# Plane-wise layout for the split hidden activations, and merged token-half instructions in the move, split, transpose and residual helpers

A Trainium2 kernel in raw Bass, reviewed for correctness before it was run.

## The reference

~~~python
import math
import jax, jax.numpy as jnp
from jax import lax
import numpy as np
D_MODEL = 2048
BATCH = 1
SEQ = 256
DEPTH = 1
MIX_WIDTH = D_MODEL
DIFF_WIDTH = MIX_WIDTH // 2
SB_WIDTH = MIX_WIDTH - DIFF_WIDTH
DIFF_HEADS = 4
DIFF_QK_DIM = DIFF_WIDTH // (2 * DIFF_HEADS)
DIFF_V_DIM = 2 * DIFF_QK_DIM
SB_HEADS = 8
SB_HEAD_DIM = SB_WIDTH // SB_HEADS
D_FF = ((8 * D_MODEL // 3 + 255) // 256) * 256
ROPE_THETA = 500000.0
ROPE_DIM = DIFF_QK_DIM // 4
Q_BLOCK = 128
EPS = 1e-5
DIFF_QK_COLS = DIFF_HEADS * DIFF_QK_DIM
DIFF_V_COLS = DIFF_HEADS * DIFF_V_DIM
IN_COLS = 4 * DIFF_QK_COLS + DIFF_V_COLS + 3 * SB_WIDTH
kernel_name = "hybrid_diffattn_stickbreaking_macaron"
def _rmsnorm(x, g):
    xf = x.astype(jnp.float32)
    y = xf * lax.rsqrt(jnp.mean(xf * xf, axis=-1, keepdims=True) + EPS)
    return (y * g.astype(jnp.float32)).astype(x.dtype)
def _swiglu(x, w_gate, w_up, w_down):
    return (jax.nn.silu(x @ w_gate) * (x @ w_up)) @ w_down
def _rope_tables(seq):
    pos = jnp.arange(seq, dtype=jnp.float32)
    inv_freq = ROPE_THETA ** (-jnp.arange(0, ROPE_DIM, 2, dtype=jnp.float32) / ROPE_DIM)
    ang = pos[:, None] * inv_freq[None, :]
    return jnp.cos(ang)[None, :, None, :], jnp.sin(ang)[None, :, None, :]
def _partial_rope(x, cos, sin):
    xf = x.astype(jnp.float32)
    half = ROPE_DIM // 2
    x1, x2, rest = xf[..., :half], xf[..., half:ROPE_DIM], xf[..., ROPE_DIM:]
    out = jnp.concatenate([x1 * cos - x2 * sin, x2 * cos + x1 * sin, rest], axis=-1)
    return out.astype(x.dtype)
def _softmax_map(q, k, mask, t0, t1):
    s = jnp.einsum('bqhd,bkhd->bhqk', q[:, t0:t1], k[:, :t1]).astype(jnp.float32) * (DIFF_QK_DIM ** -0.5)
    return jax.nn.softmax(jnp.where(mask, s, -jnp.inf), axis=-1)
def _diff_attention(q1, q2, k1, k2, v, lam):
    seq = q1.shape[1]
    vf = v.astype(jnp.float32)
    outs = []
    for i in range(seq // Q_BLOCK):
        t0, t1 = i * Q_BLOCK, (i + 1) * Q_BLOCK
        mask = jnp.arange(t0, t1)[:, None] >= jnp.arange(t1)[None, :]
        w = _softmax_map(q1, k1, mask, t0, t1) - lam * _softmax_map(q2, k2, mask, t0, t1)
        outs.append(jnp.einsum('bhqk,bkhd->bqhd', w, vf[:, :t1]))
    return jnp.concatenate(outs, axis=1)
def _stick_breaking(q, k, v):
    seq = q.shape[1]
    vf = v.astype(jnp.float32)
    scale = SB_HEAD_DIM ** -0.5
    outs = []
    for i in range(seq // Q_BLOCK):
        t0, t1 = i * Q_BLOCK, (i + 1) * Q_BLOCK
        mask = jnp.arange(t0, t1)[:, None] > jnp.arange(t1)[None, :]
        z = jnp.einsum('bqhd,bkhd->bhqk', q[:, t0:t1], k[:, :t1]).astype(jnp.float32) * scale
        log_1m_beta = jnp.where(mask, jax.nn.log_sigmoid(-z), 0.0)
        tail = lax.cumsum(log_1m_beta, axis=3, reverse=True) - log_1m_beta
        a = jnp.where(mask, jnp.exp(jax.nn.log_sigmoid(z) + tail), 0.0)
        outs.append(jnp.einsum('bhqk,bkhd->bqhd', a, vf[:, :t1]))
    return jnp.concatenate(outs, axis=1)
def setup_inputs(seed: int = 0) -> dict:
    key = jax.random.key(seed)
    ks = jax.random.split(key, 24)
    f32 = jnp.float32
    nrm = lambda k, shape, s: jax.random.normal(k, shape, f32) * s
    gain = lambda k, n: 1.0 + 0.01 * jax.random.normal(k, (DEPTH, n), f32)
    return {
        "x": jax.random.normal(ks[0], (BATCH, SEQ, D_MODEL), f32),
        "ffn1_norm": gain(ks[1], D_MODEL),
        "ffn1_w_gate": nrm(ks[2], (DEPTH, D_MODEL, D_FF), D_MODEL ** -0.5),
        "ffn1_w_up": nrm(ks[3], (DEPTH, D_MODEL, D_FF), D_MODEL ** -0.5),
        "ffn1_w_down": nrm(ks[4], (DEPTH, D_FF, D_MODEL), D_FF ** -0.5),
        "mix_norm": gain(ks[5], D_MODEL),
        "w_in": nrm(ks[6], (DEPTH, D_MODEL, IN_COLS), D_MODEL ** -0.5),
        "q_norm": gain(ks[7], DIFF_QK_DIM),
        "k_norm": gain(ks[8], DIFF_QK_DIM),
        "lambda_q1": nrm(ks[9], (DEPTH, DIFF_QK_DIM), 0.1),
        "lambda_k1": nrm(ks[10], (DEPTH, DIFF_QK_DIM), 0.1),
        "lambda_q2": nrm(ks[11], (DEPTH, DIFF_QK_DIM), 0.1),
        "lambda_k2": nrm(ks[12], (DEPTH, DIFF_QK_DIM), 0.1),
        "subln": gain(ks[13], DIFF_V_DIM),
        "w_out": nrm(ks[14], (DEPTH, MIX_WIDTH, D_MODEL), MIX_WIDTH ** -0.5),
        "ffn2_norm": gain(ks[15], D_MODEL),
        "ffn2_w_gate": nrm(ks[16], (DEPTH, D_MODEL, D_FF), D_MODEL ** -0.5),
        "ffn2_w_up": nrm(ks[17], (DEPTH, D_MODEL, D_FF), D_MODEL ** -0.5),
        "ffn2_w_down": nrm(ks[18], (DEPTH, D_FF, D_MODEL), D_FF ** -0.5),
        "final_norm": gain(ks[19], D_MODEL),
    }
def reference(x, ffn1_norm, ffn1_w_gate, ffn1_w_up, ffn1_w_down, mix_norm, w_in, q_norm, k_norm,
              lambda_q1, lambda_k1, lambda_q2, lambda_k2, subln, w_out,
              ffn2_norm, ffn2_w_gate, ffn2_w_up, ffn2_w_down, final_norm):
    b, s, _ = x.shape
    cos, sin = _rope_tables(s)
    for l in range(DEPTH):
        x = x + 0.5 * _swiglu(_rmsnorm(x, ffn1_norm[l]), ffn1_w_gate[l], ffn1_w_up[l], ffn1_w_down[l])
        u = _rmsnorm(x, mix_norm[l]) @ w_in[l]
        c = np.cumsum([0, DIFF_QK_COLS, DIFF_QK_COLS, DIFF_QK_COLS, DIFF_QK_COLS,
                       DIFF_V_COLS, SB_WIDTH, SB_WIDTH, SB_WIDTH]).tolist()
        q1, q2, k1, k2, dv, sq, sk, sv = [u[..., c[i]:c[i + 1]] for i in range(8)]
        def prep(t, g):
            t = t.reshape(b, s, DIFF_HEADS, DIFF_QK_DIM)
            return _partial_rope(_rmsnorm(t, g), cos, sin)
        q1, q2 = prep(q1, q_norm[l]), prep(q2, q_norm[l])
        k1, k2 = prep(k1, k_norm[l]), prep(k2, k_norm[l])
        dv = dv.reshape(b, s, DIFF_HEADS, DIFF_V_DIM)
        lambda_init = 0.8 - 0.6 * math.exp(-0.3 * l)
        lam = (jnp.exp(jnp.sum(lambda_q1[l].astype(jnp.float32) * lambda_k1[l].astype(jnp.float32)))
               - jnp.exp(jnp.sum(lambda_q2[l].astype(jnp.float32) * lambda_k2[l].astype(jnp.float32)))
               + lambda_init)
        a_out = _diff_attention(q1, q2, k1, k2, dv, lam)
        a_out = _rmsnorm(a_out, subln[l]) * (1.0 - lambda_init)
        a_out = a_out.reshape(b, s, DIFF_WIDTH).astype(x.dtype)
        sq = sq.reshape(b, s, SB_HEADS, SB_HEAD_DIM)
        sk = sk.reshape(b, s, SB_HEADS, SB_HEAD_DIM)
        sv = sv.reshape(b, s, SB_HEADS, SB_HEAD_DIM)
        b_out = _stick_breaking(sq, sk, sv).reshape(b, s, SB_WIDTH).astype(x.dtype)
        x = x + jnp.concatenate([a_out, b_out], axis=-1) @ w_out[l]
        x = x + 0.5 * _swiglu(_rmsnorm(x, ffn2_norm[l]), ffn2_w_gate[l], ffn2_w_up[l], ffn2_w_down[l])
        x = _rmsnorm(x, final_norm[l])
    return x
_drawn_inputs = setup_inputs
def setup_inputs(seed=0):
    import zlib
    import numpy as np
    out = dict(_drawn_inputs(seed))
    spreads = {}
    factors = {'ffn1_norm': 8.0,
     'mix_norm': 5.838,
     'q_norm': 23.653,
     'k_norm': 23.969,
     'lambda_q1': 3.513,
     'subln': 64.0,
     'ffn2_norm': 44.51,
     'final_norm': 33.894,
     'lambda_q2': 6.841,
     'lambda_k2': 3.734}
    for name, (base, spread) in spreads.items():
        noise = np.random.default_rng([zlib.crc32(name.encode()), seed]).standard_normal(out[name].shape)
        drawn = base * np.exp(spread * noise) if base else spread * noise
        out[name] = __import__('jax').numpy.asarray(drawn.astype(out[name].dtype))
    for name, factor in factors.items():
        out[name] = (out[name] * factor).astype(out[name].dtype)
    return out
~~~

## The kernel before

This version passed the check below.

Parts that the change does not touch are left out, as marked.

~~~python
from contextlib import ExitStack
import concourse.bass as bass
from concourse import mybir
F32 = mybir.dt.float32
F32R = mybir.dt.float32r
ALU = mybir.AluOpType
ACT = mybir.ActivationFunctionType
AX_X = mybir.AxisListType.X
P = 128
STRIP = 256
EPS = 1e-5
LAMBDA_INIT = 0.2
NEG = -1e30
RAW_SLOTS = 4
SPLIT_SLOTS = 2
K_SLOT = 8
CONST_COLS = {"ones": 128, "ident": 128, "minus_half": 1, "tri": 128, "causal": 384, "strict": 128,
              "strict_neg": 128, "cos": 256, "sin": 256}
FIRST_CONSTS = 257
SEVEN_PAIRS = (12, 14)
SEVEN_JOBS = (("plain", 0), ("plain", 1), ("blocks", 2), ("blocks", 3), ("plain", 4), ("sums", 2), ("sums", 3),
              ("plain", 5), ("plain", 6), ("plain", 7), ("plain", 8), ("plain", 9))
SEVEN_FREED_BY = (-4, -3, -2, -1, 0, 1, 5, 6)
WIDE_SIDE = (0, 0, None, None, 1, 0, 1, 1)
WIDE_QUARTER = (1, 2, None, None, 1, 3, 2, 3)
WIDE_PAIRS = (0, 2)
PARAM_COLS = {"gain": 64, "q_norm": 1, "k_norm": 1, "q_swapped": 1, "k_swapped": 1, "subln": 2, "lambda": 4}
# ... lines 28 to 34 left out
def hybrid_layer(nc, x_t, params, consts, ffn1_gate, ffn1_up, ffn1_down, w_in, w_out,
                 ffn2_gate, ffn2_up, ffn2_down, out_t):
    D = w_out.shape[1]
    FF = ffn1_gate.shape[1]
    T = x_t.shape[2]
    KB = D // P
    NS = D // STRIP
    HALF_K = KB // 2
    assert T == 256 and KB == 16 and FF % (2 * STRIP) == 0
    SCALE = float(P) ** -0.5
# ... lines 45 to 95 left out
    QK = D // 4
    SBW = D // 2
# ... lines 98 to 111 left out
    WIDE = 12
# ... lines 113 to 117 left out
    for p, (a, b, c) in enumerate(((29, 31, 33), (34, 36, 38), (40, 42, 46), (44, 46, 48))):
        pe_steps += [(a, "sb_scores", p), (b, "sb_sums", p), (c, "sb_values", p)]
    rank = {"values": 0, "sb_values": 0, "qk_turn": 0}
    out_moves = {23: 0, 35: 1}
    out_read_at = {22: 0, 37: 1}
    pe_steps.sort(key=lambda e: (e[0], rank.get(e[1], 1)))
    bank_sets = {"lambda": "4", "x_turn": "67", "norm": "45", "norm_spread": "6", "scores": "4567", "turn": "45", "values": "67",
                 "sb_scores": "45", "sb_sums": "67", "sb_values": "45"}
    qk_bank = lambda n: 5 if n % 2 == 0 else 4
    banks_of = lambda step: str(qk_bank(step[1])) if step[0] == "qk_turn" else bank_sets[step[0]]
    order = [("norm", 0), ("x_turn", 0)] + [e[1:] for e in pe_steps]
    order += [("x_turn", 1), ("norm", NORM_FFN2), ("norm", NORM_FINAL), ("norm_spread", NORM_FINAL)]
    before = {}
    for n, step in enumerate(order):
        before[step] = {next(e for e in reversed(order[:n]) if b in banks_of(e))
                        for b in banks_of(step) if any(b in banks_of(e) for e in order[:n])}
    with ExitStack() as ctx:
        def sbuf(name, shape, dt=F32):
            return ctx.enter_context(nc.sbuf_tensor(name, [P, *shape], dt))
        def sem(name):
            return ctx.enter_context(nc.semaphore(name))
        x_res = sbuf("x_res", [NS, 2, T])
        x_split = sbuf("x_split", [NS, 2, 2, T], F32R)
        pair_sums = sbuf("pair_sums", [2, 4, 2, P], F32R)
        h_split = sbuf("h_split", [NS, 2, 2, T], F32R)
        w_raw = sbuf("w_raw", [RAW_SLOTS, K_SLOT * STRIP])
        w_split = sbuf("w_split", [SPLIT_SLOTS, 2, K_SLOT * STRIP], F32R)
        lo_sum = sbuf("lo_sum", [2, 2, T])
        strip_sum = sbuf("strip_sum", [2, 2, T])
        squares = sbuf("squares", [2, 2, T])
        square_sum = sbuf("square_sum", [2, T])
        mean_sq = sbuf("mean_sq", [4])
        rstd = sbuf("rstd", [T])
        rstd_tok = sbuf("rstd_tok", [2])
        const_at, const_n = columns(CONST_COLS)
        param_at, param_n = columns(PARAM_COLS)
        const_sb = sbuf("const_sb", [const_n])
        param_sb = sbuf("param_sb", [param_n])
        const = lambda name: const_sb[:, const_at[name][0]:const_at[name][1]]
        param = lambda name: param_sb[:, param_at[name][0]:param_at[name][1]]
        gain = param("gain").rearrange("p (n k) -> p n k", n=4)
        rope_tok = sbuf("rope_tok", [2, 2, 2, 32])
        rest_gain = sbuf("rest_gain", [2])
        eps_mean = sbuf("eps_mean", [2, 2])
        subln_gain = sbuf("subln_gain", [2])
        lam_in = sbuf("lam_in", [2])
        lam_exp = sbuf("lam_exp", [2])
        lam_diff = sbuf("lam_diff", [1])
        neg_lam = sbuf("neg_lam", [1])
        warm = sbuf("warm", [2])
        qk = sbuf("qk", [4, 2, T])
        v = sbuf("v", [2, 2, STRIP])
        prob = sbuf("prob", [4, 384])
        prob_t = sbuf("prob_t", [2, 384])
        head_out = sbuf("head_out", [2, 2, T])
        rope_gain = squares
        normed = sbuf("normed", [2, 2, T])
        diag = prob_t[:, 0, 0:2 * P].rearrange("p (b t) -> p b t", b=2)
        pair_parts = [[tile[:, m, :, :] for m in range(2)] for tile in (squares, strip_sum)]
        S2, S3, S4, S1 = range(4)
        seven_up = squares[:, :, :, :].rearrange("p t a n -> p t (a n)")
        silu_out = normed[:, :, :, :].rearrange("p t a n -> p t (a n)")
        h_blocks = h_split[:, :, :, :, :].rearrange("p (i s) k h t -> p i (s k) h t", s=2)
        turned_32 = head_out[:, :, :, :].rearrange("p a b n -> p (a b n)").rearrange("p (q b t j) -> p q b t j", q=4, b=4, t=2)
        hidden_moved = lo_sum[:, :, :, :].rearrange("p a b n -> p (a b n)").rearrange("p (a b t j) -> p a b t j", a=4, b=4, t=2)
        out_tok = qk[:, 2:4, :, :].rearrange("p a b n -> p (a b n)")
        out_moved = [hidden_moved, normed[:, :, :, :].rearrange("p a b n -> p (a b n)").rearrange("p (a b t j) -> p a b t j", a=4, b=4, t=2)]
        hidden_tok = strip_sum[:, :, :, :].rearrange("p t a n -> p t (a n)")
        turned_tables = sbuf("turned_tables", [2, 2, 2, 2, 32])
        turned_cos, turned_sin = turned_tables[:, 0, :, :, :, :], turned_tables[:, 1, :, :, :, :]
        pair_parts.append([turned_tables[:, :, :, :, :, :].rearrange("p c n b h d -> p (c n b h d)").rearrange("p (b n) -> p b n", b=2)])
        sum_weights = sbuf("sum_weights", [2, P], F32R)
        soft_split = pair_sums[:, :, :, :, :].rearrange("p m o a t -> p (m o a t)")[:, 0:1536].rearrange("p (a h n) -> p a h n", a=2, h=2)
        rope_32 = [prob_t[:, :, :].rearrange("p a n -> p (a n)")[:, 256 * n:256 * (n + 1)] for n in range(3)] + [prob[:, 3, 0:256]]
        head_sq = sbuf("head_sq", [2, 4])
        out_sq_sum = sbuf("out_sq_sum", [4])
        head_mean = sbuf("head_mean", [2, 4])
        head_rstd = sbuf("head_rstd", [2, 4])
        out_mean_sq = sbuf("out_mean_sq", [4])
        out_rstd = sbuf("out_rstd", [4])
        seg_max = sbuf("seg_max", [4, 3])
        neg_max = sbuf("neg_max", [4, 2])
        exp_sum = sbuf("exp_sum", [4, 2])
        inv_sum = sbuf("inv_sum", [4, 2])
        out_sq = prob[:, 0:3, :].rearrange("p a b -> p (a b)")[:, 0:1024].rearrange("p (h b d) -> p h b d", h=2, b=2)
        z = prob[:, 0:2, :]
        softplus = prob[:, 2:4, :]
# ... lines 205 to 210 left out
        psum = ctx.enter_context(nc.psum_tensor("psum", [P, 8, 512], F32))
        OUT_PARTS = ((3, 4), (4, 6), (6, 9), (9, 12), (12, 14), (14, 16))
        POOL_PART = (0, 3)
# ... lines 214 to 316 left out
        LAST_STRIP = phases[-1]["s0"] + NS - 1
        LO_CREDIT = 2 * RAW_SLOTS
        USED_CREDIT = SPLIT_SLOTS
        FREED_CREDIT = 2
# ... lines 321 to 375 left out
        def _(sp):
            moves = {}
            for ph in phases:
# ... lines 379 to 421 left out
                def move_turned(count, quarters=4):
                    sp.wait_ge(hidden_32, count)
                    for q in range(quarters):
                        for a in range(4):
                            sp.dma_start(hidden_moved[32 * q:32 * q + 32, a, :, :, :], turned_32[32 * a:32 * a + 32, q, :, :, :]).then_inc(
                                hidden_landed, 16)
                def move_out(p):
                    sp.wait_ge(out_32, p + 1)
                    for q in range(4):
                        for a in range(4):
                            sp.dma_start(out_moved[p][32 * q:32 * q + 32, a, :, :, :], turned_32[32 * a:32 * a + 32, q, :, :, :]).then_inc(
                                out_landed, 16)
                def group_chunks(i):
# ... lines 435 to 504 left out
            for n, (lo, hi) in enumerate(OUT_PARTS):
                if n % 2 == 0:
                    sp.wait_ge(out_ready, n + 1)
                    sp.dma_start(out_t[:, lo:hi, :], x_blocks[:, lo:hi, :]).then_inc(out_written, 16)
            sp.wait_ge(out_written, 16 * (len(OUT_PARTS) + 1))
        @block.gpsimd
        def _(pool):
# ... lines 512 to 532 left out
            norm_rstd(NORM_FINAL)
            pool.wait_ge(x_hi_made, 8 * NORM_FINAL + NS)
            pool.wait_ge(norm_ready, 2)
            lo, hi = POOL_PART
# ... lines 537 to 539 left out
        def _(act):
# ... lines 541 to 543 left out
            def hi_part(c, slot, kn, h):
                half = kn * STRIP // 2
                nc.scalar.activation(w_split[:, slot % 2, 0, h * half:(h + 1) * half],
                                     w_raw[:, slot, h * half:(h + 1) * half], ACT.Copy).then_inc(hi_made, 1)
            def hi_parts(c, turn, slot, kn):
                act.wait_ge(landed[slot], 16 * (turn + 1))
# ... lines 550 to 583 left out
            for k in range(4):
# ... lines 585 to 588 left out
                for w in range(2):
                    act.wait_ge(landed[w] if k == 3 else piece_landed[2 * k + w], 16)
                    cols = slice(2 * STRIP * k, 2 * STRIP * (k + 1))
                    nc.scalar.activation(w_split[:, w, 0, cols], w_raw[:, w, cols], ACT.Copy).then_inc(
                        *((hi_made, 4) if k == 3 and w else (entry_hi, 1)))
            def first_x(strips):
                for st in strips:
                    act.wait_ge(x_landed[st], 16)
                    x_hi_parts(st, 0)
            first_x((2, 3))
            act.wait_ge(half_landed, 16)
            act.wait_ge(half_used, used_value(0))
            hi_part(2, 2, HALF_K, 0)
            act.wait_ge(landed[2], 16)
            act.wait_ge(chunk_used, 3)
            hi_part(2, 2, HALF_K, 1)
            act.wait_ge(landed[3], 16)
            act.wait_ge(chunk_used, 4)
            for h in range(2):
                hi_part(3, 3, HALF_K, h)
            first_squares_of(range(4))
            nc.scalar.activation(warm[:, 0:1], param_sb[:, 0:1], ACT.Silu)
            def turned_high(part, i):
                act.wait_ge(hidden_turned, part + 1)
                nc.scalar.activation(h_blocks[:, i, :, 0, :], psum[:, 6:8, :].rearrange("p s (k t) -> p (s k) t", k=2),
                                     ACT.Copy).then_inc(hidden_hi, 1)
            def moved_high(moved, i):
                act.wait_ge(hidden_landed, 256 * moved)
                for t in range(2):
                    ins = nc.scalar.activation(h_blocks[:, i, :, 0, t * P:(t + 1) * P].rearrange("p b (a j) -> p b a j", a=4),
                                               hidden_moved[:, :, :, t, :].rearrange("p a b j -> p b a j"), ACT.Copy)
                ins.then_inc(hidden_hi, 1)
            def pair_high(build, m, place):
                act.wait_ge(pair_step, 5 * (2 * build + m + 1))
                nc.scalar.activation(pair_sums[:, m, :, 0, :], pair_parts[place][m].rearrange("p b (t n) -> p (b t) n", t=2),
                                     ACT.Copy).then_inc(pair_hi, 1)
            def seven_high(ph, i, n, kn, between=None):
                kind, raw = SEVEN_JOBS[n]
                c, slot = seven_base(ph, i) + n, raw % 4
                if kind == "sums":
                    act.wait_ge(weight_sums, weight_sums_value(ph, i, raw - 2) + 3)
                else:
                    act.wait_ge(landed[slot], 16 * (ph["s0"] // 2 + 2 * i + raw // 4 + 1))
                if kind == "blocks":
                    act.wait_ge(blocks_landed[raw - 2], 16 * (seven_count(ph, i) + 1))
                half = kn * STRIP // 2
                for part, used in (((0, half), half_used), (((3 * half // 2 if kind == "blocks" else half), 2 * half), chunk_used)):
                    if between and used is chunk_used:
                        between()
                    act.wait_ge(used, used_value(c - 2))
                    nc.scalar.activation(w_split[:, n % 2, 0, part[0]:part[1]], w_raw[:, slot, part[0]:part[1]], ACT.Copy).then_inc(hi_made, 1)
            def seven_group(ph, i, at_end):
                s, g = ph["s0"] + 4 * i, ph["g0"] + i
                def silu():
                    act.wait_ge(seven_step, seven_steps(ph, i) + 5)
                    for t in range(2):
                        ins = nc.scalar.activation(silu_out[:, t, :], silu_out[:, t, :], ACT.Silu, scale=rstd_tok[:, t:t + 1])
                    ins.then_inc(silu_done, 1)
                for n in range(10):
                    seven_high(ph, i, n + 2, ph["next_kn"] if at_end and n >= 8 else ph["kn"], silu if n == 7 else None)
                    if n == 3:
                        act.wait_ge(psum_freed, freed_value(s - 1))
                        nc.scalar.activation(silu_out[:, 0, :], psum[:, 4, :], ACT.Copy).then_inc(first_product, 1)
                    if n == 7 and not (isinstance(i, int) and i == 0):
                        moved_high(ph["moved"] + i, i - 1)
# ... lines 654 to 687 left out
            def seven_wide(ph):
                for w in range(2):
                    s = ph["s0"] + 4 * w
                    for n in range(10):
                        seven_high(ph, w, n + 2, ph["kn"])
                        if n == 3:
                            act.wait_ge(psum_freed, freed_value(s - 1))
                            nc.scalar.activation(silu_out[:, 0, :], psum[:, 4, :], ACT.Copy, scale=ph["factor"]).then_inc(first_product, 1)
                        if n == 4 and w == 0:
                            moved_high(ph["last_moved"], ph["groups"] - 1)
                        if n > 7 and w:
                            pair_high(ph["build"] + 1, n - 8, 1)
            def group_norm(ph, i):
                act.wait_ge(res_done, ph["r0"] + i + 1)
                for j in range(2):
                    square_and_hi(8 * ph["norm"] + 2 * i + j, 2 * i + j, j, ph["norm"], normed if i == 3 else squares)
            def group_high(ph, i):
                act.wait_ge(res_done, ph["r0"] + i + 1)
                for j in range(2):
                    x_hi_parts(2 * i + j, ph["norm"])
# ... lines 708 to 714 left out
            def move_last_quarter(count):
                act.wait_ge(hidden_32, count)
                for a in range(4):
                    act.dma_start(hidden_moved[96:128, a, :, :, :], turned_32[32 * a:32 * a + 32, 3, :, :, :]).then_inc(hidden_landed, 16)
            def wide(ph):
                for i in range(4):
# ... lines 721 to 735 left out
            def residual(ph):
                n = ph["norm"]
                def last_strip():
                    act.wait_ge(squares_added, 8 * n + NS - 1 + 2 * n)
                    for b in range(2):
                        act.wait_ge(last_added, b + 1)
                        nc.scalar.activation(squares[:, 1, b, :], x_res[:, NS - 1, b, :], ACT.Square).then_inc(last_squared, 1)
                    act.wait_ge(last_squared, 2)
                    for b in range(2):
# ... lines 745 to 747 left out
                def norm_part(strip, j):
                    act.wait_ge(res_done, ph["r0"] + strip + 1)
                    square_and_hi(8 * n + strip, strip, j, n)
                def body(i):
# ... lines 752 to 777 left out
            def sb_hi_parts(p):
                act.wait_ge(sb_values_done, p + 1)
                nc.scalar.activation(h_split[:, 4 + p, :, 0, :], psum[:, 4:6, 0:256], ACT.Copy).then_inc(sb_hi, 1)
            def mix(ph):
                after = {cc: [] for cc in range(48)}
# ... lines 783 to 808 left out
                def qk_gain(n):
                    act.wait_ge(qk_turned, n + 1)
                    kind = (n % 4) // 2
                    nc.scalar.activation(qk[:, n % 4, :, :], psum[:, qk_bank(n), :].rearrange("p (h t) -> p h t", h=2),
                                         ACT.Copy, scale=rest_gain[:, kind:kind + 1]).then_inc(qk_ready, 1)
                def exps(p, maps):
                    if (p, maps[0]) == (0, 0):
# ... lines 816 to 835 left out
                def turn_copy(p):
                    act.wait_ge(turned, p + 1)
                    nc.scalar.activation(prob_t[:, :, :], psum[:, 4:6, 0:384], ACT.Copy).then_inc(turn_copied, 1)
                def out_square(p):
                    act.wait_ge(values_done, p + 1)
# ... lines 841 to 853 left out
                def sb_logs(p):
# ... lines 855 to 857 left out
                    nc.scalar.activation(softplus, got, ACT.Abs, scale=SCALE).then_inc(sb_abs, 1)
                    nc.scalar.activation(z, got, ACT.Copy, scale=SCALE).then_inc(sb_z, 1)
                    act.wait_ge(sb_abs, p + 1)
                    nc.scalar.activation(softplus, softplus, ACT.Exp, scale=-1.0).then_inc(sb_log, 1)
                    act.wait_ge(sb_log, 2 * p + 1)
                    nc.scalar.activation(softplus, softplus, ACT.Ln, bias=1.0).then_inc(sb_log, 1)
                def sb_soft_high(p):
                    act.wait_ge(sb_soft, 2 * p + 2)
                    nc.scalar.activation(soft_split[:, 0, :, :], softplus, ACT.Copy).then_inc(sb_soft_hi, 1)
                def sb_exp(p):
                    act.wait_ge(sb_expo, 2 * p + 2)
# ... lines 869 to 923 left out
            for n, (lo, hi) in enumerate(OUT_PARTS):
                if n == 0:
                    act.wait_ge(norm_spread_done, 3)
                    nc.scalar.activation(rstd[:, :], psum[:, 7, 0:T], ACT.Copy).then_inc(norm_ready, 1)
                if n == 5:
                    act.wait_ge(pool_scaled, 1)
                    act.dma_start(out_t[:, slice(*POOL_PART), :], x_blocks[:, slice(*POOL_PART), :]).then_inc(out_written, 16)
                if n % 2 == 1:
                    act.wait_ge(out_ready, n + 1)
                    act.dma_start(out_t[:, lo:hi, :], x_blocks[:, lo:hi, :]).then_inc(out_written, 16)
        @block.vector
        def _(dve):
# ... lines 936 to 940 left out
            def lo_parts(c, slot, kn, halves=(0, 1)):
                half = kn * STRIP // 2
                for h in halves:
                    dve.wait_ge(hi_made, hi_value(c, h))
                    part = slice(h * half, (h + 1) * half)
                    nc.vector.tensor_tensor(w_split[:, slot % 2, 1, part], w_raw[:, slot, part],
                                            w_split[:, slot % 2, 0, part].bitcast(F32), ALU.subtract).then_inc(lo_made, 1)
            def add_halves(s, j):
                bank = 2 * j
# ... lines 950 to 999 left out
            for k in range(4):
                st, b = k // 2, k % 2
                dve.wait_ge(x_hi_made if b else entry_x_hi, st + 1)
                stt(x_split[:, st, b, 1, :], x_res[:, st, b, :], gain_by_strip[:, 0, st, b:b + 1],
                    x_split[:, st, b, 0, :].bitcast(F32), ALU.mult, ALU.subtract).then_inc(x_ready if b else entry_x_ready, 1)
                for w in range(2):
                    at_end = k == 3 and w == 1
                    dve.wait_ge(*((hi_made, 4) if at_end else (entry_hi, 2 * k + w + 1)))
                    cols = slice(2 * STRIP * k, 2 * STRIP * (k + 1))
                    nc.vector.tensor_tensor(w_split[:, w, 1, cols], w_raw[:, w, cols], w_split[:, w, 0, cols].bitcast(F32),
                                            ALU.subtract).then_inc(*((lo_made, 4) if at_end else (entry_lo, 1)))
            for st in (2, 3):
                x_lo_parts(st, st, 0)
# ... lines 1013 to 1033 left out
            def finish_lambda():
                dve.wait_ge(lam_exped, 1)
                nc.vector.tensor_tensor(lam_diff[:, :], lam_exp[:, 1:2], lam_exp[:, 0:1], ALU.subtract).then_inc(lam_ready, 1)
                dve.wait_ge(lam_ready, 2)
                nc.vector.tensor_scalar(neg_lam[:, :], lam_diff[:, :], -LAMBDA_INIT, None, ALU.add).then_inc(lam_ready, 1)
                dve.wait_ge(lam_ready, 3)
            def pair_of_sums(build, m, place):
                done = 5 * (2 * build + m)
                a, early, late = pair_parts[place][m], slice(0, P), slice(P, T)
                dve.wait_ge(pair_step, done + 1)
                nc.vector.tensor_tensor(a[:, 1, late], a[:, 0, late], a[:, 1, late], ALU.subtract).then_inc(pair_step, 1)
                dve.wait_ge(pair_step, done + 2)
                nc.vector.tensor_tensor(a[:, 0, late], a[:, 0, early], a[:, 0, late], ALU.subtract).then_inc(pair_step, 1)
                dve.wait_ge(pair_step, done + 3)
                nc.vector.tensor_tensor(a[:, 0, early], a[:, 1, late], a[:, 0, early], ALU.subtract).then_inc(pair_step, 1)
                dve.wait_ge(pair_step, done + 4)
                nc.vector.tensor_tensor(a[:, 1, early], a[:, 1, early], a[:, 0, early], ALU.add).then_inc(pair_step, 1)
# ... lines 1051 to 1060 left out
            def pair_low(build, m, place):
                dve.wait_ge(pair_hi, 2 * build + m + 1)
                nc.vector.tensor_tensor(pair_sums[:, m, :, 1, :], pair_parts[place][m].rearrange("p b (t n) -> p (b t) n", t=2),
                                        pair_sums[:, m, :, 0, :].bitcast(F32), ALU.subtract).then_inc(pair_ready, 1)
            def seven_low(ph, i, n, kn):
                kind, raw = SEVEN_JOBS[n]
                c, slot, half = seven_base(ph, i) + n, raw % 4, kn * STRIP // 2
                for h, part in enumerate((slice(0, half), slice(3 * half // 2 if kind == "blocks" else half, 2 * half))):
                    dve.wait_ge(hi_made, hi_value(c, h))
                    nc.vector.tensor_tensor(w_split[:, n % 2, 1, part], w_raw[:, slot, part], w_split[:, n % 2, 0, part].bitcast(F32),
                                            ALU.subtract).then_inc(lo_made, 1)
            def sum_blocks(ph, i, m):
                b = w_raw[:, 2 + m, :].rearrange("p (q n) -> p q n", n=2 * STRIP)
# ... lines 1074 to 1080 left out
            def seven_gates(ph, i):
# ... lines 1082 to 1089 left out
                dve.wait_ge(seven_step, done + 3)
                nc.vector.tensor_tensor(seven_up[:, 0, :], psum[:, 5, :], seven_up[:, 0, :], ALU.subtract).then_inc(seven_step, 1)
                nc.vector.tensor_tensor(silu_out[:, 1, :], psum[:, 1, :], seven_up[:, 1, :], ALU.add).then_inc(seven_step, 1)
                nc.vector.tensor_tensor(seven_up[:, 1, :], psum[:, 5, :], seven_up[:, 1, :], ALU.subtract).then_inc(seven_step, 1)
            def seven_ups(ph, i):
                s = ph["s0"] + 4 * i
# ... lines 1096 to 1109 left out
            def seven_group(ph, i, at_end):
                s, g = ph["s0"] + 4 * i, ph["g0"] + i
                at_first = isinstance(i, int) and i == 0
                for n in range(10):
# ... lines 1114 to 1122 left out
                        seven_gates(ph, i)
                    if n == 8 and not at_first:
                        moved_low(i - 1, g - 1)
                    if at_end and ph["h_build"] is not None:
                        if n == 5:
                            pair_of_hidden(ph["h_build"], 0, 2)
                        if n == 7:
                            pair_low(ph["h_build"], 0, 2)
                            dve.wait_ge(hidden_32, ph["moved"] + i)
                            pair_of_hidden(ph["h_build"], 1, 1)
                        if n == 8:
                            pair_low(ph["h_build"], 1, 1)
                    if n == 4 and at_first and ph["after"]["turns"] and ph["after"]["norm"] is None:
                        x_from_moved(ph["after"], 3)
                    if n == 9 and not (at_end and ph["all_moved"] and ph["h_build"] is None):
                        seven_hidden(ph, i)
                        if not at_end or ph["h_build"] is not None:
                            turn_blocks(s)
            def turned_low(i, g):
                dve.wait_ge(hidden_hi, g + 1)
                nc.vector.tensor_tensor(h_blocks[:, i, :, 1, :], psum[:, 6:8, :].rearrange("p s (k t) -> p (s k) t", k=2),
                                        h_blocks[:, i, :, 0, :].bitcast(F32), ALU.subtract).then_inc(hidden_ready, 1)
            def moved_low(i, g):
                dve.wait_ge(hidden_hi, g + 1)
                for t in range(2):
                    high, low = (h_blocks[:, i, :, n, t * P:(t + 1) * P].rearrange("p b (a j) -> p b a j", a=4) for n in range(2))
                    ins = nc.vector.tensor_tensor(low, hidden_moved[:, :, :, t, :].rearrange("p a b j -> p b a j"),
                                                  high.bitcast(F32), ALU.subtract)
                ins.then_inc(hidden_ready, 1)
            def turn_blocks(s):
                dve.wait_ge(psum_freed, freed_value(s + 3))
                for t in range(2):
                    ins = nc.vector.transpose(turned_32[:, :, :, t, :].rearrange("p q b j -> p b q j"),
                                              hidden_tok[:, t, :].rearrange("p (b q j) -> p b q j", b=4, q=4))
                ins.then_inc(hidden_32, 1)
            def ffn_in(ph):
                def body(i):
                    s = ph["s0"] + 4 * i
                    g = ph["g0"] + i
                    at_first = isinstance(i, int) and i == 0
                    at_end = isinstance(i, int) and i == ph["bodies"] - 1
                    if not (at_first and ph["entry"]):
                        seven_group(ph, i, at_end)
                        return
                    for j in range(8):
                        if j == 0 and at_first and ph["entry"] and ph["norm"]:
                            x_from_turn(ph["after"])
                        if j == 7:
                            dve.wait_ge(chunk_used, used_value(2 * s + 7))
                            dve.wait_ge(silu_done, g + 1)
                            if ph["entry"] and at_first and ph["part"]:
                                dve.wait_ge(hidden_turned, ph["part"])
                            for t in range(2):
                                ins = stt(hidden_tok[:, t, :], psum[:, 2 + t, :], rstd_tok[:, t:t + 1], silu_out[:, t, :],
                                          ALU.mult, ALU.mult)
                                ins.then_inc(*((psum_freed, 4) if t else (hidden_done, 1)))
                            if at_end and ph["all_moved"]:
                                turn_blocks(s)
                        if ph is phases[0] and at_first and j in (2, 4):
# ... lines 1182 to 1207 left out
            def seven_wide(ph):
# ... lines 1209 to 1212 left out
                for w in range(2):
# ... lines 1214 to 1216 left out
                    for n in range(10):
# ... lines 1218 to 1247 left out
                                scaled_add(left[:, t, :], t, addend if ph["first"] else left[:, t, :])
                            dve.wait_ge(wide_step, done + per_group - 2)
                            dve.sem_inc(psum_freed, 2)
                        if w and n == 7:
                            dve.wait_ge(hidden_32, ph["last_moved"])
                            pair_of_blocks(ph["build"] + 1, ph["x_norm"], 0, 1)
                        if w and n > 7:
                            pair_low(ph["build"] + 1, n - 8, 1)
                        if w and n == 8:
                            pair_of_blocks(ph["build"] + 1, ph["x_norm"], 1, 1)
            def group_x_lo(ph, i):
                for j in range(2):
                    x_lo_parts(8 * ph["norm"] + 2 * i + j, 2 * i + j, ph["norm"])
            def group_sums(ph, i):
                for j in range(2):
                    add_squares(8 * ph["norm"] + 2 * i + j, (normed if i == 3 else squares)[:, j, :, :], ph["norm"])
                if i == 3:
                    fold_sum(ph["norm"])
            def x_from_turn(ph):
                dve.wait_ge(x_turned, 1 if ph["norm"] == NORM_MIX else 2)
                strips = x_res[:, NS - 2:NS, :, :]
                nc.vector.tensor_tensor(strips, psum[:, 6:8, :].rearrange("p s (k t) -> p s k t", k=2), strips, ALU.add).then_inc(res_done, 1)
            def x_from_moved(ph, i):
                dve.wait_ge(hidden_landed, 256 * (ph["moved"] + i + 1))
                for t in range(2):
                    blocks = x_blocks[:, 4 * i:4 * i + 4, t * P:(t + 1) * P].rearrange("p b (a j) -> p b a j", a=4)
                    ins = nc.vector.tensor_tensor(blocks, hidden_moved[:, :, :, t, :].rearrange("p a b j -> p b a j"), blocks, ALU.add)
                ins.then_inc(res_done, 1)
            def wide(ph):
                for i in range(4):
                    bank = 2 * (i % 2)
                    sums = hidden_tok if ph["g0"] is None else delta[i]
                    by_move = ph["turns"] and (i < 3 or ph["norm"] is None)
                    for q in range(ph["chunks"]):
                        c = 2 * ph["s0"] + ph["chunks"] * i + q + 2
                        if q == ph["chunks"] - 1:
                            dve.wait_ge(chunk_used, used_value(c - 2))
                            for t in range(2):
                                if ph["g0"] is None and by_move:
                                    continue
                                got = psum[:, bank + t, :]
                                if ph["first"]:
                                    ins = nc.vector.tensor_scalar(sums[:, t, :], got, ph["factor"], None, ALU.mult)
                                else:
                                    ins = stt(sums[:, t, :], got, ph["factor"], sums[:, t, :], ALU.mult, ALU.add)
                                ins.then_inc(*((psum_freed, freed_steps(ph)[i]) if t else (delta_made, 1)))
                        elif i + q == 0 and ph["g0"] is None:
                            sb_lo_parts(3)
                        elif i + q == 0 and not ph["all_moved"]:
                            turned_low(ph["groups"] - 1, ph["g0"] + ph["groups"] - 1)
                        if not (q == ph["chunks"] - 1 and by_move and ph["g0"] is None):
                            lo_parts(c, c % 4, ph["kn"])
# ... lines 1300 to 1303 left out
                        if q == ph["chunks"] - 1 and by_move:
# ... lines 1305 to 1316 left out
                            else:
                                ins.then_inc(hidden_32, 1)
                        if q == (1 if ph["chunks"] == 3 else 0) and i > 1 and ph["norm"] is not None:
                            group_x_lo(ph, i - 2)
                            group_sums(ph, i - 2)
            def residual(ph):
                n = ph["norm"]
                def body(i):
                    at_start = isinstance(i, int) and i == 0
                    at_end = isinstance(i, int) and i == ph["bodies"] - 1
                    for j in range(2):
# ... lines 1328 to 1352 left out
                        nc.vector.tensor_tensor(x_res[:, strip, :, :], x_res[:, strip, :, :], lo_sum[:, j, :, :],
                                                ALU.add).then_inc(res_done, 1)
                        if n is not None and at_end and j:
                            x_lo_and_sum(8 * n + strip, strip, j, n)
                loop(dve, ph["bodies"], body, first=True, last=n is not None or ph["kn"] != ph["next_kn"])
            def sb_lo_parts(p):
                dve.wait_ge(sb_hi, p + 1)
                nc.vector.tensor_tensor(h_split[:, 4 + p, :, 1, :], psum[:, 4:6, 0:256],
                                        h_split[:, 4 + p, :, 0, :].bitcast(F32), ALU.subtract).then_inc(sb_ready, 1)
            def mix(ph):
                after = {cc: [] for cc in range(50)}
# ... lines 1364 to 1457 left out
                def sb_soft_low(p):
                    dve.wait_ge(sb_soft_hi, p + 1)
                    nc.vector.tensor_tensor(soft_split[:, 1, :, :], softplus, soft_split[:, 0, :, :].bitcast(F32),
                                            ALU.subtract).then_inc(sb_soft_lo, 1)
                def sb_exponent(p):
                    dve.wait_ge(sb_sums_done, p + 1)
                    nc.vector.tensor_tensor(sb_weight, z, psum[:, 6:8, 0:384], ALU.subtract).then_inc(sb_expo, 1)
                    dve.wait_ge(sb_expo, 2 * p + 1)
                    nc.vector.tensor_tensor(diagonals(sb_weight), diagonals(sb_weight), on_diagonals("strict_neg"),
# ... lines 1467 to 1557 left out
            dve.wait_ge(norm_spread_done, 2)
            dve.wait_ge(x_hi_made, 8 * NORM_FINAL + NS)
            for lo, hi in OUT_PARTS:
                nc.vector.tensor_tensor(x_blocks[:, lo:hi, :], x_blocks[:, lo:hi, :],
                                        psum[:, 6, 0:T].unsqueeze(1).broadcast_to([P, hi - lo, T]), ALU.mult).then_inc(out_ready, 1)
        @block.tensor
        def _(pe):
# ... lines 1565 to 1588 left out
            def chunk(c, slot, j, kn, second, left, block_ready=None, still=False, turning=None):
                pe.wait_ge(lo_made, lo_value(c))
                w = w_split[:, slot % 2, :, 0:kn * STRIP].rearrange("p l (k n) -> p l k n", n=STRIP)
                for k in range(kn):
# ... lines 1593 to 1598 left out
                    last = second and k == kn - 1
                    def high(b):
                        cols = slice(b * P, (b + 1) * P)
                        one, other = (a[:, 0, cols], w[:, :, k, :]) if still else (w[:, 0, k, cols], a)
# ... lines 1603 to 1956 left out
def kernel(x, ffn1_norm, ffn1_w_gate, ffn1_w_up, ffn1_w_down, mix_norm, w_in, q_norm, k_norm, lambda_q1, lambda_k1,
# ... lines 1958 to 1974 left out
    args = [nc.dram_tensor(f"in_{n}", a.shape, F32, kind="ExternalInput").ap() for n, a in arrays.items()]
    out = nc.dram_tensor("out_t", (P, blocks, tokens), F32, kind="ExternalOutput").ap()
# ... lines 1977 to 1981 left out
~~~

## The change

The hidden activations' high and low parts are stored as two planes of sixteen 256-token blocks, so that a block index and its token half fold into one constant stride of 128. `moved_high`, `moved_low` and `x_from_moved` can then process both token halves in one instruction with three free dimensions. `turn_blocks` does the same with one Vector transpose over both halves. `h_split` and `h_blocks` stay as views with their old index order, so the remaining code is unchanged, and the Scalar and Vector queues carry fewer fixed instruction costs.

~~~diff
--- before.py
+++ after.py
@@ -138,9 +138,10 @@
             return ctx.enter_context(nc.semaphore(name))
         x_res = sbuf("x_res", [NS, 2, T])
         x_split = sbuf("x_split", [NS, 2, 2, T], F32R)
         pair_sums = sbuf("pair_sums", [2, 4, 2, P], F32R)
-        h_split = sbuf("h_split", [NS, 2, 2, T], F32R)
+        h_planes = sbuf("h_planes", [2, KB, T], F32R)
+        h_split = h_planes[:, :, :, :].rearrange("p h (s k) t -> p s k h t", k=2)
         w_raw = sbuf("w_raw", [RAW_SLOTS, K_SLOT * STRIP])
         w_split = sbuf("w_split", [SPLIT_SLOTS, 2, K_SLOT * STRIP], F32R)
         lo_sum = sbuf("lo_sum", [2, 2, T])
         strip_sum = sbuf("strip_sum", [2, 2, T])
@@ -176,9 +177,10 @@
         pair_parts = [[tile[:, m, :, :] for m in range(2)] for tile in (squares, strip_sum)]
         S2, S3, S4, S1 = range(4)
         seven_up = squares[:, :, :, :].rearrange("p t a n -> p t (a n)")
         silu_out = normed[:, :, :, :].rearrange("p t a n -> p t (a n)")
-        h_blocks = h_split[:, :, :, :, :].rearrange("p (i s) k h t -> p i (s k) h t", s=2)
+        h_groups = h_planes[:, :, :, :].rearrange("p h (i b) (t a j) -> p i h (b t) a j", b=4, a=4, t=2)
+        h_blocks = h_planes[:, :, :, :].rearrange("p h (i b) t -> p i b h t", b=4)
         turned_32 = head_out[:, :, :, :].rearrange("p a b n -> p (a b n)").rearrange("p (q b t j) -> p q b t j", q=4, b=4, t=2)
         hidden_moved = lo_sum[:, :, :, :].rearrange("p a b n -> p (a b n)").rearrange("p (a b t j) -> p a b t j", a=4, b=4, t=2)
         out_tok = qk[:, 2:4, :, :].rearrange("p a b n -> p (a b n)")
         out_moved = [hidden_moved, normed[:, :, :, :].rearrange("p a b n -> p (a b n)").rearrange("p (a b t j) -> p a b t j", a=4, b=4, t=2)]
@@ -613,12 +615,10 @@
                 nc.scalar.activation(h_blocks[:, i, :, 0, :], psum[:, 6:8, :].rearrange("p s (k t) -> p (s k) t", k=2),
                                      ACT.Copy).then_inc(hidden_hi, 1)
             def moved_high(moved, i):
                 act.wait_ge(hidden_landed, 256 * moved)
-                for t in range(2):
-                    ins = nc.scalar.activation(h_blocks[:, i, :, 0, t * P:(t + 1) * P].rearrange("p b (a j) -> p b a j", a=4),
-                                               hidden_moved[:, :, :, t, :].rearrange("p a b j -> p b a j"), ACT.Copy)
-                ins.then_inc(hidden_hi, 1)
+                nc.scalar.activation(h_groups[:, i, 0, :, :, :], hidden_moved.rearrange("p a b t j -> p (b t) a j"),
+                                     ACT.Copy).then_inc(hidden_hi, 1)
             def pair_high(build, m, place):
                 act.wait_ge(pair_step, 5 * (2 * build + m + 1))
                 nc.scalar.activation(pair_sums[:, m, :, 0, :], pair_parts[place][m].rearrange("p b (t n) -> p (b t) n", t=2),
                                      ACT.Copy).then_inc(pair_hi, 1)
@@ -1143,19 +1143,14 @@
                 nc.vector.tensor_tensor(h_blocks[:, i, :, 1, :], psum[:, 6:8, :].rearrange("p s (k t) -> p (s k) t", k=2),
                                         h_blocks[:, i, :, 0, :].bitcast(F32), ALU.subtract).then_inc(hidden_ready, 1)
             def moved_low(i, g):
                 dve.wait_ge(hidden_hi, g + 1)
-                for t in range(2):
-                    high, low = (h_blocks[:, i, :, n, t * P:(t + 1) * P].rearrange("p b (a j) -> p b a j", a=4) for n in range(2))
-                    ins = nc.vector.tensor_tensor(low, hidden_moved[:, :, :, t, :].rearrange("p a b j -> p b a j"),
-                                                  high.bitcast(F32), ALU.subtract)
-                ins.then_inc(hidden_ready, 1)
+                nc.vector.tensor_tensor(h_groups[:, i, 1, :, :, :], hidden_moved.rearrange("p a b t j -> p (b t) a j"),
+                                        h_groups[:, i, 0, :, :, :].bitcast(F32), ALU.subtract).then_inc(hidden_ready, 1)
             def turn_blocks(s):
                 dve.wait_ge(psum_freed, freed_value(s + 3))
-                for t in range(2):
-                    ins = nc.vector.transpose(turned_32[:, :, :, t, :].rearrange("p q b j -> p b q j"),
-                                              hidden_tok[:, t, :].rearrange("p (b q j) -> p b q j", b=4, q=4))
-                ins.then_inc(hidden_32, 1)
+                nc.vector.transpose(turned_32.rearrange("p q b t j -> p t b q j"),
+                                    hidden_tok.rearrange("p t (b q j) -> p t b q j", b=4, q=4)).then_inc(hidden_32, 1)
             def ffn_in(ph):
                 def body(i):
                     s = ph["s0"] + 4 * i
                     g = ph["g0"] + i
@@ -1268,12 +1263,10 @@
                 strips = x_res[:, NS - 2:NS, :, :]
                 nc.vector.tensor_tensor(strips, psum[:, 6:8, :].rearrange("p s (k t) -> p s k t", k=2), strips, ALU.add).then_inc(res_done, 1)
             def x_from_moved(ph, i):
                 dve.wait_ge(hidden_landed, 256 * (ph["moved"] + i + 1))
-                for t in range(2):
-                    blocks = x_blocks[:, 4 * i:4 * i + 4, t * P:(t + 1) * P].rearrange("p b (a j) -> p b a j", a=4)
-                    ins = nc.vector.tensor_tensor(blocks, hidden_moved[:, :, :, t, :].rearrange("p a b j -> p b a j"), blocks, ALU.add)
-                ins.then_inc(res_done, 1)
+                blocks = x_blocks[:, 4 * i:4 * i + 4, :].rearrange("p b (t a j) -> p (b t) a j", t=2, a=4)
+                nc.vector.tensor_tensor(blocks, hidden_moved.rearrange("p a b t j -> p (b t) a j"), blocks, ALU.add).then_inc(res_done, 1)
             def wide(ph):
                 for i in range(4):
                     bank = 2 * (i % 2)
                     sums = hidden_tok if ph["g0"] is None else delta[i]
~~~

## The check

The check is the build for the chip, then a run in the instruction-level simulator with its race detector on. The run must end, and the outputs must be finite and agree with the reference within bounds. The ways it can end:

A. it passes
B. a data race: two accesses to the same memory (SBUF, PSUM or DRAM) that nothing orders, a PSUM bank conflict among them
C. a semaphore race: a wait that different increments can meet, or an increment or clear that is not ordered with a wait and can change what the wait sees
D. deadlock or hang: instructions wait on each other for ever, whether the build finds the cycle, the simulator stops, or the run times out
E. NaN or inf turns up in an output or on the way
F. wrong values: finite, but they differ from the reference by more than the check allows
G. a read of memory that was never written or still holds another tile's data, or an access out of bounds
H. the build refuses the kernel: no space, an operand or instruction that the hardware rules do not allow, or a check of the builder such as low-precision accumulation
I. the chip stops the program with an error

## The review, before the run

**Layout of `h_planes`.** The old tensor was `[NS, 2, 2, T]` and the new one is `[2, KB, T]`. Both hold 8192 elements per partition, so SBUF use does not change. The view `"p h (s k) t -> p s k h t"` maps every (s, k, h, t) to one unique address, with strides 512, 256, 4096 and 1. Writers and readers that go through `h_split[:, 4 + p, :, 0, :]` or `h_blocks[:, i, :, 0, :]` keep their shapes and meet at the same address.

**Group view.** In `h_groups`, b has stride 256 and t has stride 128 with count 2, so `(b t)` folds to stride 128, count 8. Group i starts at 1024·i inside a plane, and i still has size 4 for a register index. In `hidden_moved` the strides are a 256, b 64, t 32, j 1, so `(b t)` folds to stride 32, count 8.

For a=3, b=2, t=1 the source is 768+128+32 = 928. The destination is 5·128+3·32 = 736, which equals 512+128+96 in the old indexing. Safe.

**Dimension counts.** `moved_low` and `x_from_moved` use 8×4×32, three free dimensions per operand. The Trainium skill ("DVE: scalar operands, raw-bit mode, write accounting and state across instructions") gives a three-tensor layout with three 3-D patterns, so these fit. `moved_high` also keeps three, as before.

**TensorE operand.** `a` is now `[2, 256]` with a plane step of 4096 instead of a contiguous 512. The still path already streams `w[:, :, k, :]`, which has the same two-plane form. The step fits a 16-bit field. A hidden line that folds k with h, or h with t, would fail at build; none is visible, and `chunk` indexes `a[:, 0, cols]`, so h is kept separate.

**Race tracking of strided reads.** A TensorE read of both planes now spans 4096 elements, while ScalarE may be writing another group inside that span. The bytes are disjoint. A detector that used the span would already have objected to `w[:, :, k, :]` reads of the second half beside `lo_parts` writes to the first half of the low plane. That code passed.

**Semaphores.** `hidden_hi`, `hidden_ready`, `hidden_32` and `res_done` each rose by one on the second of two instructions. They now rise by one on the only instruction, so all counts match over every trip. The waits are unchanged and precede the whole operation: `act.wait_ge(hidden_landed, 256 * moved)`, `dve.wait_ge(hidden_hi, g + 1)`, `dve.wait_ge(psum_freed, freed_value(s + 3))`.

**Reused buffers.** `turned_32` is rewritten at n == 9, after `moved_low(i - 1, g - 1)` at n == 8 has waited for `hidden_hi`. That increment follows all 16 moves of the earlier group. The order is as before.

**In-place residual add.** `blocks` is both input and output with an identical pattern, and x strides 256/128 fold to 8×4×32. Each element is read and written once. Safe.

**Merged transpose, the place of least trust.** The input strides t 512, b 128, q 32, j 1 collapse to a contiguous 1024. The output strides are t 32, b 64, q 256, j 1. No neighbouring pair folds in that order, so the output needs four free dimensions where the old one needed three.

The values are right: t=1, b=2, q=3 reads 864 and writes 928, the same pair as the old loop. Each run of 32 remains one transpose block.

The question is only whether this instruction takes a four-dimensional pattern. The Trainium skill's page "SBUF — State Buffer" describes an operand as a start address with the ISA's 4-D step/count layout, which favours it. The limit of three 3-D patterns belongs to the tensor-tensor form, and a transpose has one source. No visible line uses a four-dimensional transpose, so a refusal remains the main risk.

**Numerics and initialisation.** The arithmetic and dtypes are the same, including `.bitcast(F32)` on the high part. Each group's 1024 elements per plane are all written before `hidden_ready`.

Chances: A 0.76, B 0.03, C 0.01, D 0.02, E 0.01, F 0.04, G 0.02, H 0.10, I 0.01.

Forecast: A

## The result

The version passed the check. It also gave the right result on a Trainium2 chip.

## Which parts matter

Each of these was run through the same check:

- the change without its part at lines 617 to 620 (from `for t in range(2):`) of the kernel before: passed the check
- the change without its part at lines 1147 to 1157 (from `for t in range(2):`) of the kernel before: passed the check
- the change without its part at lines 1272 to 1275 (from `for t in range(2):`) of the kernel before: passed the check

## Why

The change has two halves: a new address map for the hidden parts, and four merged instructions. The first moves the hidden parts to new addresses, but every writer and reader shown still agrees on the address of each element; the second keeps every source and destination pair and every semaphore count. The version passed the check and gave the right result on a Trainium2 chip.

**The address map.** `h_planes` is `[2, KB, T]`, and `h_split` and `h_blocks` are views of it with their old index order. The runs with a part left out test these views directly. Without the `moved_high` part, the high plane is written through `h_blocks` in two halves while `moved_low` reads it through `h_groups`. Without the `moved_low` and `turn_blocks` part, the writer uses `h_groups` and the reader uses `h_blocks`. Both passed, so the two views name the same bytes.

The plane layout is what lets `moved_high` and `moved_low` write `(b t)` as one dimension of the hidden parts; the other two merges do not touch it. In the old `[NS, 2, 2, T]` a block stepped 512 and a token half 128, so four blocks of two halves did not fold into one step. Now a block steps 256, and `(b t)` is step 128, count 8. The old layout offers no such step: a single step of 128 would run into the low part.

**Merged copies and subtracts.** `hidden_moved` has steps a 256, b 64, t 32, j 1, so `"p a b t j -> p (b t) a j"` is 8 by 4 by 32 with steps 32, 256, 1. The destination order is the same. Writing `(t b)` would not fold on either side: t steps 32 against 64 for b in the source, and 128 against 256 in the destination, so no constant step covers the pair in that order (not run). `x_from_moved` adds in place with one pattern for input and output; the run without that part passed too.

**The merged transpose.** The output `"p q b t j -> p t b q j"` has steps 32, 64, 256, 1, and no neighbouring pair folds. It therefore needs four free dimensions, one more than before. The input `"p t (b q j) -> p t b q j"` walks the same t, b, q order, so each run of 32 meets its old destination. The full version passed, so the build accepts this pattern and the simulator handles it correctly. Swapping t and b on one side would have mismatched the shapes, 2 by 4 against 4 by 2 (not run).

**Semaphores.** In each old helper only the second instruction carried `then_inc`. The single instruction now carries it, so `hidden_hi`, `hidden_ready`, `hidden_32` and `res_done` rise by one per call as before. An increment in each half of the old loops would have been two, and the merge would have left the waits short; the old code had one.

**Orders around the reused buffers.** `moved_high` waits for `256 * moved`. One group has 16 moves of 16, or 256, so both halves have landed. `moved_low` waits for `hidden_hi`. In `seven_group` the Vector queue issues `moved_low(i - 1, g - 1)` at n == 8 and `turn_blocks(s)` at n == 9. The moves into `hidden_moved` wait on `hidden_32`, which `turn_blocks` raises, so with a count that includes that call they come after the subtract that reads the earlier group. The counts passed to `move_turned` are in lines left out.

**Not settled.** No run isolates the layout from all the merges, or `moved_low` from `turn_blocks`. No times are given, so any gain in speed is unknown. The TensorE lines that build the hidden operand are left out; their safety rests on the pass.

## On a chip

A simulator pass leaves open whether the real Vector engine walks the four-dimension transpose pattern in the simulator's order, and whether the merged instructions save time. The reported right result on a Trainium2 chip answers the first for this version; nothing shown answers the second.

## The review in hindsight

The forecast was right. The deciding step was to work out the strides on both sides of each merged instruction: a=3, b=2, t=1 for the split, and t=1, b=2, q=3 for the transpose. Counting one increment per call then closed the semaphores.

The transpose was rightly named as the place of least trust. Its 0.10 for H came from a real gap, since no visible line used a four-dimension transpose; the page on operands pointed to acceptance, and the pass confirmed it.

One buffer was not closed. The review argued the reuse of `turned_32` but not of `hidden_moved`, which the next moves overwrite. The order was there to quote, short of the count passed to the wait: `moved_low(i - 1, g - 1)` at n == 8, `turn_blocks(s)` at n == 9, and `sp.wait_ge(hidden_32, count)` before the moves.

## What to carry to other kernels

When two instructions become one, write out the strides of every operand and confirm that each pair written as one index has one constant step, and that the order is the same on both sides. Count the free dimensions that remain after folding for each operand, since an output may not fold where its input does. Check which of the old instructions carried the increment, so that the total per call stays the same. When a layout changes under old views, pair each writer's view with each reader's view and compare addresses.
